# Transformer layer with stick-breaking and softmax attention and routed experts

A Trainium2 kernel in raw Bass, and a series of changes to it. Each change is traced through the code, then its result is given.

The kernel is one block of five hand-written engine programs, ordered only by semaphores. The sync engine streams weight chunks and expert weights; the scalar engine and GpSimd split each weight chunk into a high and a low part, so that `split_products` keeps precision in three matmuls. The tensor engine projects queries and keys for one pair of heads while it scores and combines others, first with stick-breaking weights and then with softmax weights. After the first layer norm a router picks two experts per row, and the 32 experts run through two-deep buffers (`GU`, `DN`, `hid`, `y_rows`) and a six-slot weight ring, with GpSimd gathering and scattering the rows. Extra passes run only when `n_passes` exceeds 1.

## The inputs

The reference program's inputs, by name, type and shape:

~~~text
x: float32 [1, 512, 1024]
w_in: float32 [1, 1024, 3072]
w_out: float32 [1, 1024, 1024]
rel_bias: float32 [1, 8, 257]
ln1_g: float32 [1, 1024]
ln1_b: float32 [1, 1024]
w_group: float32 [1, 1024, 4]
b_group: float32 [1, 4]
w_expert: float32 [1, 4, 1024, 8]
b_expert: float32 [1, 4, 8]
w_gate: float32 [1, 4, 8, 1024, 256]
w_up: float32 [1, 4, 8, 1024, 256]
w_down: float32 [1, 4, 8, 256, 1024]
ln2_g: float32 [1, 1024]
ln2_b: float32 [1, 1024]
~~~

## The kernel

This version passes the check below. Parts that the changes do not touch are left out, as marked.

~~~python
from contextlib import ExitStack
import concourse.bass as bass
from concourse import mybir
F32 = mybir.dt.float32
F32R = mybir.dt.float32r
BF16 = mybir.dt.bfloat16
I32 = mybir.dt.int32
ALU = mybir.AluOpType
ACT = mybir.ActivationFunctionType
AX = mybir.AxisListType
P = 128
NEG = -1e30
BIG = 64.0
FAR = 1 << 20
LN_EPS = 1e-5
ds = bass.ds
def build(nc, x, w_in, w_out, rel_bias, ln1_g, ln1_b, w_group, b_group, w_expert, b_expert,
          w_gate, w_up, w_down, ln2_g, ln2_b, out):
    DEPTH, D, _ = w_in.shape
    S = x.shape[1]
    T = S // P
    KD = D // P
    DH = 64
    D_SB = D // 2
    PAIRS_SB = D_SB // P
    PAIRS = D // P
    HEADS_CA = rel_bias.shape[1]
    REL = rel_bias.shape[2]
    CLIP = REL // 2
    G = w_group.shape[2]
    EG = w_expert.shape[3]
    E = G * EG
    F = w_gate.shape[4]
    FB = F // P
    ALPHA = (2.0 * DEPTH) ** 0.25
    SCALE = DH ** -0.5
    SLOTS = 64
    RING = 6
    EXPERT_ROUNDS = E // RING
    XES = 3
    assert RING % XES == 0 and RING % 2 == 0
    assert DEPTH == 1 and T == 4 and KD == 8 and E == 32 and FB == 2 and PAIRS_SB == 4
    CHUNKS_V = KD
    FIRST_QK = CHUNKS_V
    FIRST_OUT = FIRST_QK + 2 * PAIRS
    CHUNKS = FIRST_OUT + KD
    UNITS = T
    W = [(b + 1) * P for b in range(T)]
    h_dram = nc.dram_tensor("h_rows", [S, D], F32).ap()
    y_dram = nc.dram_tensor("expert_rows", [2 * S, D], F32).ap()
    LINE = S + P - 1
    line_dram = nc.dram_tensor("bias_lines", [HEADS_CA, P, LINE], F32).ap()
    with ExitStack() as ctx:
        base = (nc.sbuf_base + 63) // 64 * 64
        top = [base]
        def at(name, shape, dt, offset):
            return nc.alloc_sbuf_tensor_at(name, shape, dt, offset=offset)
        def size(shape, dt):
            n = 2 if dt == BF16 else 4
            for d in shape[1:]:
                n *= d
            return (n + 31) // 32 * 32
        def sb(name, shape, dt=F32):
            t = at(name, shape, dt, top[0])
            top[0] += size(shape, dt)
            return t
        def sem(name):
            return ctx.enter_context(nc.semaphore(name))
# ... lines 69 to 138 left out
        Z = sb("Z", [P, 2, 2, S])
        L = sb("L", [P, 2, 2, S])
        R = sb("R", [P, 2, S])
# ... lines 142 to 159 left out
        SLOT = (2 * KD * F + FB * D) * 4
# ... lines 161 to 178 left out
        bank = ctx.enter_context(nc.psum_tensor("bank", [P, 8, 512], F32))
        SC = bank[:, 0:2, :]
        TR = [bank[:, 2, :], bank[:, 3, :]]
        PQ, PK = bank[:, 4, :], bank[:, 5, :]
        PV = bank[:, 6, :]
        YT = bank[:, 7, :]
        XE = bank[:, 6, :].rearrange("p (c s) -> p c s", c=KD)
        GU = [bank[:, 4 + i, 0:2 * FB * SLOTS].rearrange("p (j s) -> p j s", s=SLOTS) for i in range(2)]
        DN = [bank[:, 2 * i:2 * i + 2, :] for i in range(2)]
# ... lines 188 to 241 left out
        def everywhere(row, n):
            return bass.AP(row.tensor, row.offset, [[0, P], [1, n]])
        def unit(i, o):
            return UNITS * i + o
        slot0_uses = (E + RING - 1) // RING
        STICK, SOFT = "stick-breaking", "softmax"
        ORDER = list(range(T - 1, -1, -1))
        CREDIT_TR, CREDIT_WT, CREDIT_PV = 2, 1, 1
        CREDIT_WLOG, CREDIT_SCAN, CREDIT_Z = 2, 1, 1
        block = ctx.enter_context(nc.Block())
        @block.sync
        def _(sp):
            for t in range(T):
                sp.dma_start(hx[:, t, :], x_v[:, t, :]).then_inc(s_x[t], 16)
            def chunk_free(n):
                if not isinstance(n, int) or n >= 2:
                    sp.wait_ge(s_hi, n - 1)
                    sp.wait_ge(s_lo, n - 1)
# ... lines 260 to 291 left out
            def expert_matrix(r, e, which):
                one = slice(e, e + 1) if isinstance(e, int) else ds(e, 1)
                if which == 0:
                    sp.dma_start(gate_w[r][:, :, :].rearrange("p c f -> p (c f)"),
                                 w_gate_v[:, one, :].rearrange("p e n -> p (e n)")).then_inc(s_gate_w[r], 16)
                elif which == 1:
                    sp.dma_start(up_w[r][:, :, :].rearrange("p c f -> p (c f)"),
                                 w_up_v[:, one, :].rearrange("p e n -> p (e n)")).then_inc(s_up_w[r], 16)
                else:
                    sp.dma_start(down_w[r][:, :, :],
                                 w_down_v[:, one, :, :].rearrange("p e b d -> p (e b) d")).then_inc(s_down_w[r], 16)
            def expert_weights(r, e):
                for which in range(3):
                    expert_matrix(r, e, which)
            for n in range(FIRST_OUT, CHUNKS):
# ... lines 307 to 309 left out
                if done == 0:
                    sp.wait_ge(s_pk, PAIRS)
                    sp.wait_ge(s_pv[1], PAIRS * UNITS + CREDIT_PV)
                    sp.wait_ge(s_yt, PAIRS + 1)
# ... lines 314 to 323 left out
            expert_weights(5, 5)
            def one_before(r, round_):
                sp.wait_ge(s_gate_w[(r - 1) % RING], 16 * round_ + (16 if r >= 1 else 0))
                sp.nop(nofuse=True)
            def refill(r, e):
                sp.wait_ge(s_gu, e + (1 - RING))
                sp.nop(nofuse=True)
                expert_matrix(r, e, 0)
                expert_matrix(r, e, 1)
                sp.wait_ge(s_dn, e + (1 - RING))
                sp.nop(nofuse=True)
                expert_matrix(r, e, 2)
# ... lines 336 to 364 left out
        def _(pool):
# ... lines 366 to 371 left out
            pool.affine_select(out=causal[:, (T - 1) * P:], in_=causal[:, (T - 1) * P:], compare_op=ALU.is_gt,
                               fill=NEG, base=0, pattern=[[-1, P]], channel_multiplier=1).then_inc(s_mask, 1)
            pool.memset(ones[:, :], 1.0).then_inc(s_const, 1)
            pool.iota(iota_i[:, :], pattern=[[1, SLOTS]], base=0, channel_multiplier=0).then_inc(s_const, 1)
# ... lines 376 to 381 left out
            def low_part(n, slot):
                pool.wait_ge(s_hi, n + 1)
                nc.gpsimd.tensor_tensor(w_lo[:, slot, :], raw[:, slot, :], w_hi[:, slot, :].bitcast(F32),
                                        ALU.subtract).then_inc(s_lo, 1)
            for n in range(FIRST_QK + 4):
                low_part(n, n % 2)
            def relu(i, o):
                b = ORDER[o]
                u = unit(i, o)
                pool.wait_ge(s_z, u + 1 + CREDIT_Z)
                pool.wait_ge(s_scan, u + CREDIT_SCAN)
                pool.nop(nofuse=True)
                nc.gpsimd.tensor_scalar(R[:, :, 0:W[b]], Z[:, b % 2, :, 0:W[b]], 0.0, None,
                                        ALU.max).then_inc(s_relu, 1)
# ... lines 396 to 404 left out
            def shifted(n, vector=shift):
                t = n % T
                pool.wait_ge(s_gain, n + 1)
                nc.gpsimd.tensor_tensor(hx[:, t, :], hx[:, t, :], vector[:, :], ALU.add).then_inc(s_h, 1)
# ... lines 409 to 416 left out
            def get(a, n, e):
                nc.gpsimd.tensor_copy(idx_get[:, a:a + 1], idx_all[:, 0, ds(e, 1)]).then_inc(s_gidx, 1)
                pool.wait_ge(s_gidx, n + 1)
                pool.nop(nofuse=True)
                pool.indirect_dma_start(
                    out=xe[:, a, :], out_offset=None, in_=h_dram,
                    in_offset=bass.IndirectOffsetOnAxis(ap=idx_get[:, a:a + 1], axis=0), bounds_check=S - 1,
                    oob_is_err=False).then_inc(s_get[a], 16)
            def put(q, n, e):
                nc.gpsimd.tensor_copy(idx_put[:, q:q + 1], idx_all[:, 1, ds(e, 1)]).then_inc(s_pidx, 1)
                pool.wait_ge(s_pidx, n + 1)
                pool.wait_ge(s_yd, n + 1)
                pool.nop(nofuse=True)
                pool.indirect_dma_start(
                    out=y_dram, out_offset=bass.IndirectOffsetOnAxis(ap=idx_put[:, q:q + 1], axis=0),
                    in_=y_rows[0:SLOTS, q, :], in_offset=None, bounds_check=2 * S - 1,
                    oob_is_err=False).then_inc(s_put[q], 16)
            for n in range(XES):
                get(n, n, n)
            def get_again(a, n):
                pool.wait_ge(s_xeT, n - XES + 1)
                pool.nop(nofuse=True)
                get(a, n, n)
            def step(n, r, use, more=True):
                if more:
                    get_again((r + 1) % XES, n + XES + 1)
                if not isinstance(n, int) or n >= 2:
                    pool.wait_ge(s_put[r % 2], 16 * use)
                    pool.nop(nofuse=True)
                put(r % 2, n, n)
# ... lines 447 to 454 left out
            for q in range(2):
                pool.wait_ge(s_put[q], 16 * (E // 2))
            pool.wait_ge(s_passes, 1)
            n_passes = pool.value_load(passes_i[0:1, 0:1], min_val=0, max_val=S // SLOTS)
            with pool.If(n_passes > 1):
                with pool.Fori(1, n_passes) as ps:
                    pool.wait_ge(s_idx, ps + 1)
                    pool.nop(nofuse=True)
                    with pool.Fori(0, E) as e:
                        n = E * ps + e
                        get(0, n, e)
                        put(0, n, e)
                        pool.wait_ge(s_put[0], 16 * n + (16 - 8 * E))
                        pool.nop(nofuse=True)
            with pool.Else():
# ... lines 470 to 475 left out
        def _(act):
# ... lines 477 to 486 left out
            act.sem_inc(s_yTl, 1)
            def high_part(n, slot, use, used=None):
                act.wait_ge(s_raw[slot], 16 * use + 16)
                if used is not None:
                    act.wait_ge(*used)
                    act.wait_ge(s_lo, n - 1)
                nc.scalar.activation(w_hi[:, slot, :], raw[:, slot, :], ACT.Copy).then_inc(s_hi, 1)
            def turned_x(c):
                act.wait_ge(s_xT, c + 1)
                nc.scalar.activation(xT_hi[:, c, :], bank[:, c, :], ACT.Copy).then_inc(s_xTh, 1)
# ... lines 497 to 512 left out
            def k_high(i):
                act.wait_ge(s_pk, i + 1)
                if not isinstance(i, int) or i > 0:
                    act.wait_ge(s_sc, unit(i, 0))
                for h in range(2):
                    for half in range(2):
                        ins = nc.scalar.activation(k_hi[half * DH:(half + 1) * DH, h, :],
                                                   PK[h * DH:(h + 1) * DH, :], ACT.Copy)
                    ins.then_inc(s_khi, 1)
            def q_high(i):
                act.wait_ge(s_pq, i + 1)
                for h in range(2):
                    own = slice(h * DH, (h + 1) * DH)
                    ins = nc.scalar.activation(q_both[own, h, :], PQ[own, :], ACT.Copy, scale=SCALE)
                ins.then_inc(s_qhi, 1)
            k_high(0)
            high_part(FIRST_QK + 2, 0, FIRST_QK // 2 + 1, (s_pk, 1))
            q_high(0)
            high_part(FIRST_QK + 3, 1, FIRST_QK // 2 + 1, (s_pq, 1))
            def weights_out(i, o, h=0):
                b, u = ORDER[o], unit(i, o)
                act.wait_ge(s_tr[h], u + 1 + CREDIT_TR)
                act.wait_ge(s_pv[h], u + CREDIT_PV)
                nc.scalar.activation(wT[:, h, 0:W[b]], TR[h][:, 0:W[b]], ACT.Copy).then_inc(s_wT[h], 1)
            def softplus(i, o):
                b, u = ORDER[o], unit(i, o)
                z, l = Z[:, b % 2, :, 0:W[b]], L[:, b % 2, :, 0:W[b]]
                act.wait_ge(s_z, u + 1 + CREDIT_Z)
                act.wait_ge(s_wlog, u + 1)
                nc.scalar.activation(l, z, ACT.Abs).then_inc(s_abs, 1)
                act.wait_ge(s_abs, u + 1)
                nc.scalar.activation(l, l, ACT.Exp, scale=-1.0).then_inc(s_exp, 1)
                act.wait_ge(s_exp, u + 1)
                nc.scalar.activation(l, l, ACT.Ln, bias=1.0).then_inc(s_ln, 1)
            def weights(i, o):
                b, u = ORDER[o], unit(i, o)
                z = Z[:, b % 2, :, 0:W[b]]
                act.wait_ge(s_wlog, u + 1 + CREDIT_WLOG)
                nc.scalar.activation(z, z, ACT.Exp).then_inc(s_p, 1)
            def soft_weights(i, o):
                b, u = ORDER[o], unit(i, o)
                act.wait_ge(s_nmx, u - UNITS * PAIRS_SB + 1)
                for h in range(2):
                    z = Z[:, b % 2, h, 0:W[b]]
                    ins = nc.scalar.activation(z, z, ACT.Exp, bias=nnear[:, b % 2, h:h + 1],
                                               accum_out=psumd[:, b % 2, h:h + 1])
                ins.then_inc(s_p, 1)
            def pair(i, kind, before):
                last = i + (-1)
# ... lines 562 to 599 left out
            def centre(n):
                t = n % T
                act.wait_ge(s_mean, n + 1)
                nc.scalar.activation(hx[:, t, :], hx[:, t, :], ACT.Identity, bias=nmean[:, n:n + 1]
                                     ).then_inc(s_centred, 1)
                act.wait_ge(s_centred, n + 1)
                if n % T >= 2:
                    act.wait_ge(s_sq, n - 1)
                nc.scalar.activation(squares[:, t % 2, :], hx[:, t, :], ACT.Square,
                                     accum_out=row_sq[:, n:n + 1]).then_inc(s_sq, 1)
            def root(n):
                act.wait_ge(s_sq, n + 1)
                nc.scalar.activation(std[:, n:n + 1], row_sq[:, n:n + 1], ACT.Sqrt, bias=eps[:, 0:1], scale=1.0 / D
                                     ).then_inc(s_sqrt, 1)
            def centre_and_root(first):
                for n in range(first, first + T):
                    centre(n)
                    root(n)
# ... lines 618 to 629 left out
            for t in range(T):
                nc.scalar.activation(hx[:, t, :], hx[:, t, :], ACT.Copy, scale=ALPHA).then_inc(s_scaled, 1)
            def down_high(n, r, use):
                act.wait_ge(s_down_w[r], 16 * use + 16)
                if not isinstance(n, int) or n >= 1:
                    act.wait_ge(s_dn, n)
                else:
                    act.wait_ge(s_h, T)
                nc.scalar.activation(down_hi[:, :, :], down_w[r][:, :, :], ACT.Copy).then_inc(s_dhi, 1)
            def silu(q, n):
                act.wait_ge(s_gu, n + 1)
                if not isinstance(n, int) or n >= 2:
                    act.wait_ge(s_prod, n - 1)
                nc.scalar.activation(silu_g[:, q, :, :], GU[q][:, 0:FB, :], ACT.Silu).then_inc(s_silu, 1)
            def rows_low(q, n, put_uses):
                act.wait_ge(s_dn, n + 1)
                if not isinstance(n, int) or n >= 2:
                    act.wait_ge(s_put[q], 16 * put_uses)
                nc.scalar.activation(y_rows[0:SLOTS, q, :].rearrange("p (j n) -> p j n", j=2),
                                     DN[q][SLOTS:2 * SLOTS, :, :], ACT.Copy).then_inc(s_ya, 1)
            def step(n, r, q, use, put_uses, more=True):
                if more:
                    silu(1 - q, n + 1)
                    down_high(n + 1, r, use)
                rows_low(q, n, put_uses)
            act.wait_ge(s_scaled, T)
            down_high(0, 0, 0)
            silu(0, 0)
            for n in range(RING):
                step(n, (n + 1) % RING, n % 2, (n + 1) // RING, n // 2)
            with act.Fori(1, EXPERT_ROUNDS) as rd:
                for r in range(RING):
                    step(rd * RING + r, (r + 1) % RING, r % 2, rd + (r + 1) // RING, rd * (RING // 2) + r // 2)
            for n in range(RING * EXPERT_ROUNDS, E):
                step(n, (n + 1) % RING, n % 2, (n + 1) // RING, n // 2, more=n + 1 < E)
            act.wait_ge(s_passes, 1)
            n_passes = act.value_load(passes_i[0:1, 0:1], min_val=0, max_val=S // SLOTS)
            with act.If(n_passes > 1):
                with act.Fori(1, n_passes) as ps:
                    with act.Fori(0, E) as e:
                        n = E * ps + e
                        down_high(n, 0, n - E + slot0_uses)
                        silu(0, n)
                        rows_low(0, n, n + (-E // 2))
# ... lines 674 to 677 left out
        def _(dve):
# ... lines 679 to 688 left out
            nc.vector.memset(bias[0:P // 2, :, S - P // 2:], NEG).then_inc(s_bmask, 1)
            dve.wait_ge(s_const, 2)
            nc.vector.tensor_copy(iota_f[:, :], iota_i[:, :]).then_inc(s_bmask, 1)
            dve.wait_ge(s_bmask, 2)
            nc.vector.tensor_scalar(iota_big[:, :], iota_f[:, 0:EG], BIG, None, ALU.add).then_inc(s_bmask, 1)
            dve.wait_ge(s_const, 4)
            nc.vector.tensor_copy(ids_f[:, :, :, :], ids_i[:, :, :, :]).then_inc(s_bmask, 1)
            dve.wait_ge(s_vused, CHUNKS_V)
            for b in (5, 1, 3, 7):
                nc.vector.tensor_copy(values[:, b % 4, (b // 4) * D_SB:(b // 4 + 1) * D_SB], bank[:, b, :]
                                      ).then_inc(s_vout_d, 1)
            def q_out(i):
                dve.wait_ge(s_qhi, i + 1)
                for h in range(2):
                    own, other = slice(h * DH, (h + 1) * DH), slice((1 - h) * DH, (2 - h) * DH)
                    ins = nc.vector.scalar_tensor_tensor(out=q_both[other, h, :], in0=PQ[own, :], scalar=SCALE,
                                                         in1=q_both[own, h, :].bitcast(F32), op0=ALU.mult,
                                                         op1=ALU.subtract)
                ins.then_inc(s_q, 1)
            def k_out(i):
                for h in range(2):
                    dve.wait_ge(s_khi, 2 * i + (h + 1))
                    own = slice(h * DH, (h + 1) * DH)
                    for half in range(2):
                        ins = nc.vector.tensor_tensor(k_lo[half * DH:(half + 1) * DH, h, :], PK[own, :],
                                                      k_hi[own, h, :].bitcast(F32), ALU.subtract)
                ins.then_inc(s_k, 1)
            k_out(0)
            q_out(0)
            def weights_out(i, o, h=1):
                b, u = ORDER[o], unit(i, o)
                dve.wait_ge(s_tr[h], u + 1 + CREDIT_TR)
                dve.wait_ge(s_pv[h], u + CREDIT_PV)
                nc.vector.tensor_copy(wT[:, h, 0:W[b]], TR[h][:, 0:W[b]]).then_inc(s_wT[h], 1)
            def z_free(u):
                dve.wait_ge(s_tr[1], u + 1)
            def masked(i, o):
                b, u = ORDER[o], unit(i, o)
                dve.wait_ge(s_sc, u + 1)
                z_free(u)
                nc.vector.tensor_tensor(Z[:, b % 2, :, 0:W[b]], SC[:, :, 0:W[b]],
                                        causal[:, S - W[b]:].unsqueeze(1).broadcast_to([P, 2, W[b]]),
                                        ALU.add).then_inc(s_z, 1)
            def later_sum(i, o):
                b, u = ORDER[o], unit(i, o)
                dve.wait_ge(s_ln, u + 1)
                dve.wait_ge(s_relu, u + 1)
                for h in range(2):
                    l, r = L[:, b % 2, h, 0:W[b]][:, ::-1], R[:, h, 0:W[b]][:, ::-1]
                    ins = nc.vector.tensor_tensor_scan(l, l, r, 0.0, ALU.add, ALU.add)
                ins.then_inc(s_scan, 1)
                dve.wait_ge(s_scan, u + 1 + CREDIT_SCAN)
                z = Z[:, b % 2, :, 0:W[b]]
                nc.vector.tensor_tensor(z, z, L[:, b % 2, :, 0:W[b]], ALU.subtract).then_inc(s_wlog, 1)
            def y_out(i, kind):
# ... lines 744 to 748 left out
                else:
                    dve.wait_ge(s_inv, unit(i + 1, 0) - first_u)
                    nc.vector.tensor_tensor(y_pair[:, :, :].rearrange("p t (h d) -> p t h d", h=2),
                                            PV.rearrange("p (t h d) -> p t h d", t=T, h=2),
                                            pinv[:, :, :].unsqueeze(3).broadcast_to([P, T, 2, DH]),
                                            ALU.mult).then_inc(s_y, 1)
            def pair_out(i):
                dve.wait_ge(s_yt, i + 2)
                nc.vector.tensor_scalar(yT_hi[:, ds(i, 1), :].rearrange("p c s -> p (c s)"), YT, 1.0, None,
                                        ALU.mult).then_inc(s_yTh, 1)
                dve.wait_ge(s_yTh, i + 1)
                nc.vector.tensor_tensor(yT_lo[:, ds(i, 1), :].rearrange("p c s -> p (c s)"), YT,
                                        yT_hi[:, ds(i, 1), :].rearrange("p c s -> p (c s)").bitcast(F32),
                                        ALU.subtract).then_inc(s_yTl, 1)
# ... lines 763 to 776 left out
            def inverse(i, o):
                b, u = ORDER[o], unit(i, o)
                if o == 0:
                    dve.wait_ge(s_y, i + 1)
                dve.wait_ge(s_p, u + 1)
                nc.vector.reciprocal(pinv[:, b, :], psumd[:, b % 2, :]).then_inc(s_inv, 1)
# ... lines 783 to 829 left out
            def mean(n):
                dve.wait_ge(s_res, n + 1)
                nc.vector.tensor_scalar(nmean[:, n:n + 1], row_sum[:, n:n + 1], -1.0 / D, None, ALU.mult
                                        ).then_inc(s_mean, 1)
            def scaled(n, vector=gain):
                t = n % T
                dve.wait_ge(s_sqrt, n + 1)
                nc.vector.reciprocal(rstd[:, n:n + 1], std[:, n:n + 1]).then_inc(s_rstd, 1)
                dve.wait_ge(s_rstd, n + 1)
                nc.vector.scalar_tensor_tensor(out=hx[:, t, :], in0=hx[:, t, :], scalar=rstd[:, n:n + 1],
                                               in1=vector[:, :], op0=ALU.mult, op1=ALU.mult).then_inc(s_gain, 1)
            dve.wait_ge(s_vec, 32)
            for t in range(T):
                dve.wait_ge(s_mix, t + 1)
                nc.vector.scalar_tensor_tensor(out=hx[:, t, :], in0=hx[:, t, :], scalar=ALPHA,
                                               in1=bank[:, 2 * t:2 * t + 2, :].rearrange("p b n -> p (b n)"),
                                               op0=ALU.mult, op1=ALU.add, accum_out=row_sum[:, t:t + 1]
                                               ).then_inc(s_res, 1)
                mean(t)
                if t >= 2:
                    scaled(t - 2)
            def half_hT(t):
                dve.wait_ge(s_hT, t + 1)
                nc.vector.tensor_copy(hT[:, KD // 2:, t * P:(t + 1) * P],
                                      bank[:, 2 * t + 1, :].rearrange("p (c s) -> p c s", c=KD // 2)
                                      ).then_inc(s_hTe_dve, 1)
            scaled(T - 2)
            half_hT(0)
            scaled(T - 1)
            for t in range(1, T):
                half_hT(t)
            steps = [0]
            def then(ins):
                steps[0] += 1
                ins.then_inc(s_route, 1)
                dve.wait_ge(s_route, steps[0])
            def across(a, n):
                return a.unsqueeze(2).broadcast_to([P, T, n])
            def iota(n):
                return iota_f[:, 0:n].unsqueeze(1).broadcast_to([P, T, n])
            def first_max(values_, best, index, n):
                then(nc.vector.tensor_tensor(same[:, :, 0:n], values_, across(best, n), ALU.is_equal))
                then(nc.vector.scalar_tensor_tensor(
                    out=cand[:, :, 0:n], in0=same[:, :, 0:n], scalar=-BIG,
                    in1=iota_big[:, 0:n].unsqueeze(1).broadcast_to([P, T, n]), op0=ALU.mult, op1=ALU.add))
                then(nc.vector.tensor_reduce(index, cand[:, :, 0:n], AX.X, ALU.min))
            dve.wait_ge(s_logit, T)
            dve.wait_ge(s_rw, 16 * (3 + G))
            LG = bank[:, 0, 0:T * (G + E)].rearrange("p (t n) -> p t n", t=T)
# ... lines 879 to 912 left out
            RK = bank[:, 1, 0:T * E].rearrange("p (t e) -> p t e", t=T)
# ... lines 914 to 942 left out
            def step(q, n):
                dve.wait_ge(s_xeT, n + 1)
                wait_gu(n)
                nc.vector.tensor_copy(xeT[:, q, :, :], XE).then_inc(s_xeTs, 1)
            def wait_gu(n):
                if not isinstance(n, int) or n >= 2:
                    dve.wait_ge(s_gu, n - 1)
            def finish(q, n):
                dve.wait_ge(s_silu, n + 1)
                if not isinstance(n, int) or n >= 2:
                    dve.wait_ge(s_dn, n - 1)
                nc.vector.tensor_tensor(hid[:, q, :, :], silu_g[:, q, :, :], GU[q][:, FB:, :], ALU.mult
                                        ).then_inc(s_prod, 1)
                dve.wait_ge(s_prod, n + 1)
                nc.vector.tensor_scalar(hid_both[:, q, :, 0:SLOTS], hid[:, q, :, :], 1.0, None, ALU.mult
                                        ).then_inc(s_hid_hi, 1)
                dve.wait_ge(s_hid_hi, n + 1)
                nc.vector.tensor_tensor(hid_both[:, q, :, SLOTS:], hid[:, q, :, :],
                                        hid_both[:, q, :, 0:SLOTS].bitcast(F32), ALU.subtract).then_inc(s_hid, 1)
            def down_low(n, r):
                dve.wait_ge(s_dhi, n + 1)
                nc.vector.tensor_tensor(down_lo[r][:, :, :], down_w[r][:, :, :], down_hi[:, :, :].bitcast(F32),
                                        ALU.subtract).then_inc(s_dlo, 1)
            def rows_out(q, n):
                dve.wait_ge(s_ya, n + 1)
                rows = y_rows[0:SLOTS, q, :].rearrange("p (j n) -> p j n", j=2)
                nc.vector.tensor_tensor(rows, rows, DN[q][0:SLOTS, :, :], ALU.add).then_inc(s_yd, 1)
            def expert_step(n, r, q, left=2):
                if left >= 1:
                    finish(1 - q, n + 1)
                if left >= 2:
                    step(q, n + 2)
                if left >= 1:
                    down_low(n + 1, r)
                rows_out(q, n)
            step(0, 0)
            down_low(0, 0)
            step(1, 1)
            finish(0, 0)
            for n in range(RING):
                expert_step(n, (n + 1) % RING, n % 2)
            with dve.Fori(1, EXPERT_ROUNDS) as rd:
                for r in range(RING):
                    expert_step(rd * RING + r, (r + 1) % RING, r % 2)
            for n in range(RING * EXPERT_ROUNDS, E):
                expert_step(n, (n + 1) % RING, n % 2, left=E - 1 - n)
            n_passes = dve.value_load(passes_i[0:1, 0:1], min_val=0, max_val=S // SLOTS)
            with dve.If(n_passes > 1):
                with dve.Fori(1, n_passes) as ps:
                    dve.wait_ge(s_put[0], 16 * E * ps + (-8 * E))
                    dve.wait_ge(s_put[1], 16 * (E // 2))
                    nc.vector.tensor_scalar(rank[:, :, :], rank[:, :, :], float(-SLOTS), None, ALU.add
                                            ).then_inc(s_lower, 1)
                    dve.wait_ge(s_lower, ps)
                    fill_slots(ps)
                    with dve.Fori(0, E) as e:
                        n = E * ps + e
                        step(0, n)
                        down_low(n, 0)
                        finish(0, n)
                        rows_out(0, n)
            with dve.Else():
                dve.nop(nofuse=True)
            dve.wait_ge(s_scaled, T)
            dve.wait_ge(s_vec2, 32)
            for t in range(T):
                dve.wait_ge(s_first[t], 32)
                n = T + t
                nc.vector.scalar_tensor_tensor(out=hx[:, t, :], in0=first_y[:, t, :], scalar=gate[:, 0, t:t + 1],
                                               in1=hx[:, t, :], op0=ALU.mult, op1=ALU.add).then_inc(s_res1, 1)
                dve.wait_ge(s_res1, t + 1)
                nc.vector.scalar_tensor_tensor(out=hx[:, t, :], in0=second_y[:, t, :], scalar=gate[:, 1, t:t + 1],
                                               in1=hx[:, t, :], op0=ALU.mult, op1=ALU.add,
                                               accum_out=row_sum[:, n:n + 1]).then_inc(s_res, 1)
                mean(n)
# ... lines 1018 to 1021 left out
        def _(pe):
# ... lines 1023 to 1029 left out
            def split_products(dst, a_hi, a_lo, b_hi, b_lo, start, stop):
                nc.tensor.matmul(dst, a_hi, b_hi, start=start, stop=False)
                nc.tensor.matmul(dst, a_lo, b_hi, start=False, stop=False)
                return nc.tensor.matmul(dst, a_hi, b_lo, start=False, stop=stop)
            for c in range(KD):
                pe.wait_ge(s_lo, c + 1)
                for g in range(2):
                    for t in range(T):
                        if c == 0:
                            pe.wait_ge(s_xTl, 4 * g + t + 1)
                        a = slice(t * P, (t + 1) * P)
                        n = slice(g * D_SB, (g + 1) * D_SB)
                        mm = split_products(bank[:, 4 * g + t, :], xT_hi[:, c, a], xT_lo[:, c, a],
                                            w_hi[:, c % 2, n], w_lo[:, c % 2, n], c == 0, c == KD - 1)
                mm.then_inc(s_vused, 1)
            def project(dst, n, slot, cs, done):
                if cs.start == 0:
                    pe.wait_ge(s_lo, n + 1)
                for c in range(KD)[cs]:
                    w = slice(c * P, (c + 1) * P)
                    mm = split_products(dst, w_hi[:, slot, w], w_lo[:, slot, w], xT_hi[:, c, :], xT_lo[:, c, :],
                                        c == 0, c == KD - 1)
                if cs.stop == KD:
                    mm.then_inc(done, 1)
            def project_q(i, part):
                if part == 0 and not (isinstance(i, int) and i == 0):
                    pe.wait_ge(s_q, i)
                project(PQ, FIRST_QK + 1 + 2 * i, 1, slice(2 * part, 2 * part + 2), s_pq)
            def project_k(i, part):
                if part == 0 and not (isinstance(i, int) and i == 0):
                    pe.wait_ge(s_k, i)
                project(PK, FIRST_QK + 2 * i, 0, slice(2 * part, 2 * part + 2), s_pk)
            def scores(i, o):
                b, u = ORDER[o], unit(i, o)
                if o == 0:
                    pe.wait_ge(s_q, i + 1)
                    pe.wait_ge(s_k, i + 1)
                pe.wait_ge(s_z, u + CREDIT_Z)
                for h in range(2):
                    q = q_both[:, h, b * P:(b + 1) * P]
                    nc.tensor.matmul(SC[:, h, 0:W[b]], q, k_hi[:, h, 0:W[b]], start=True, stop=False)
                    mm = nc.tensor.matmul(SC[:, h, 0:W[b]], q, k_lo[:, h, 0:W[b]], start=False, stop=True)
                mm.then_inc(s_sc, 1)
            def turn(i, o):
                b, u = ORDER[o], unit(i, o)
                pe.wait_ge(s_p, u + 1)
                for h in range(2):
                    pe.wait_ge(s_wT[h], u + CREDIT_WT)
                    for j in range(b + 1):
                        keys = slice(j * P, (j + 1) * P)
                        mm = nc.tensor.transpose(TR[h][:, keys], Z[:, b % 2, h, keys], ident[:, :])
                    mm.then_inc(s_tr[h], 1)
            def combine(i, o):
                b, u = ORDER[o], unit(i, o)
                if o == 0:
                    pe.wait_ge(s_y, i + 1)
                for h in range(2):
                    pe.wait_ge(s_wT[h], u + 1 + CREDIT_WT)
                    for j in range(b + 1):
                        v = values[:, j, ds(i * P + h * DH, DH)] if not isinstance(i, int) else \
                            values[:, j, i * P + h * DH:i * P + (h + 1) * DH]
                        mm = nc.tensor.matmul(PV[:, b * P + h * DH:b * P + (h + 1) * DH],
                                              wT[:, h, j * P:(j + 1) * P], v, start=(j == 0), stop=(j == b))
                    mm.then_inc(s_pv[h], 1)
            def turn_y(i):
                pe.wait_ge(s_y, i + 2)
                pe.wait_ge(s_yTl, i + 1)
                for t in range(T):
                    mm = nc.tensor.transpose(YT[:, t * P:(t + 1) * P], y_pair[:, t, :], ident[:, :])
                mm.then_inc(s_yt, 1)
            pe.wait_ge(s_vout_a, 1)
            pe.wait_ge(s_vout_d, 1)
            for part in range(4):
                project_k(0, part)
            for part in range(4):
                project_q(0, part)
            pe.wait_ge(s_vout_a, 4)
            pe.wait_ge(s_vout_d, 4)
            def pair(i, kind, before):
                last = i + (-1)
                ahead = not isinstance(i, int) or i + 1 < PAIRS
                def fill(project_, *parts):
                    for part in parts if ahead else ():
                        project_(i + 1, part)
                scores(i, 0)
                fill(project_k, 0)
                if before:
                    turn(last, 2)
                fill(project_k, 1)
                if before:
                    turn(last, 3)
                    combine(last, 2)
                scores(i, 1)
                if before:
                    combine(last, 3)
                fill(project_k, 2, 3)
                if before:
                    turn_y(last)
                fill(project_q, 0, 1)
                turn(i, 0)
                scores(i, 2)
                fill(project_q, 2)
                scores(i, 3)
                combine(i, 0)
                turn(i, 1)
                fill(project_q, 3)
                combine(i, 1)
            pair(0, STICK, None)
            with pe.Fori(1, PAIRS_SB) as i:
                pair(i, STICK, STICK)
# ... lines 1140 to 1162 left out
            def turn_h(t):
                pe.wait_ge(s_h, t + 1)
                for c in range(KD):
                    mm = nc.tensor.transpose(bank[:, 2 * t + c // 4, c % 4 * P:(c % 4 + 1) * P], hx[:, t, c::KD],
                                             ident[:, :])
                mm.then_inc(s_hT, 1)
            def route(t):
                pe.wait_ge(s_hTe_act, t + 1)
                pe.wait_ge(s_hTe_dve, t + 1)
                for c in range(KD):
                    mm = nc.tensor.matmul(bank[:, 0, t * (G + E):(t + 1) * (G + E)], hT[:, c, t * P:(t + 1) * P],
                                          w_route[:, c, :], start=(c == 0), stop=(c == KD - 1))
                mm.then_inc(s_logit, 1)
# ... lines 1176 to 1186 left out
            for t in range(T):
                mm = nc.tensor.matmul(bank[:, 2, 0:E], ones[:, :], chosen_b[:, t, :], start=(t == 0),
                                      stop=(t == T - 1))
            mm.then_inc(s_rank, 1)
            def slots(ps):
                pe.wait_ge(s_slots, ps + 1)
                for j in range(2 * T):
                    mm = nc.tensor.matmul(bank[0:SLOTS, 7, 0:2 * E], at_rank[:, j, :],
                                          ids_at[:, j, :, :].rearrange("p c e -> p (c e)"),
                                          start=(j == 0), stop=(j == 2 * T - 1))
                mm.then_inc(s_slotted, 1)
            slots(0)
            def turn_x(a, n, use):
                pe.wait_ge(s_get[a], 16 * use + 16)
                if not isinstance(n, int) or n > 0:
                    pe.wait_ge(s_xeTs, n)
                    pe.nop(nofuse=True)
                for c in range(KD):
                    mm = nc.tensor.transpose(XE[:, c, :], xe[:, a, c::KD], ident[0:SLOTS, 0:SLOTS])
                mm.then_inc(s_xeT, 1)
            def gate_up(q, n, r, use):
                pe.wait_ge(s_xeTs, n + 1)
                if not isinstance(n, int) or n >= 2:
                    pe.wait_ge(s_prod, n - 1)
                for w, here, first in ((gate_w[r], s_gate_w[r], 0), (up_w[r], s_up_w[r], FB)):
                    pe.wait_ge(here, 16 * use + 16)
                    for b in range(FB):
                        for c in range(KD):
                            mm = nc.tensor.matmul(GU[q][:, first + b, :], w[:, c, b * P:(b + 1) * P],
                                                  xeT[:, q, c, :], start=(c == 0), stop=(c == KD - 1))
                mm.then_inc(s_gu, 1)
            def down(q, n, r):
                pe.wait_ge(s_hid, n + 1)
                pe.wait_ge(s_dlo, n + 1)
                if not isinstance(n, int) or n >= 2:
                    pe.wait_ge(s_yd, n - 1)
                for j in range(2):
                    cols = slice(j * 512, (j + 1) * 512)
                    for b in range(FB):
                        nc.tensor.matmul(DN[q][:, j, :], hid_both[:, q, b, :], down_hi[:, b, cols],
                                         start=(b == 0), stop=False)
                        mm = nc.tensor.matmul(DN[q][:, j, :], hid_both[:, q, b, :], down_lo[r][:, b, cols],
                                              start=False, stop=(b == FB - 1))
                mm.then_inc(s_dn, 1)
            pe.wait_ge(s_passes, 1)
            turn_x(0, 0, 0)
            gate_up(0, 0, 0, 0)
            turn_x(1, 1, 0)
            def expert_step(n, r, q, use, round_, left=2):
                if left >= 1:
                    gate_up(1 - q, n + 1, (r + 1) % RING, round_ + (r + 1) // RING)
                if left >= 2:
                    turn_x((r + 2) % XES, n + 2, use)
                down(q, n, r)
            for r in range(RING):
                expert_step(r, r, r % 2, (r + 2) // XES, 0)
            with pe.Fori(1, EXPERT_ROUNDS) as rd:
                for r in range(RING):
                    expert_step(rd * RING + r, r, r % 2, rd * (RING // XES) + (r + 2) // XES, rd)
            for n in range(RING * EXPERT_ROUNDS, E):
                expert_step(n, n % RING, n % 2, (n + 2) // XES, n // RING, left=E - 1 - n)
            n_passes = pe.value_load(passes_i[0:1, 0:1], min_val=0, max_val=S // SLOTS)
            with pe.If(n_passes > 1):
                with pe.Fori(1, n_passes) as ps:
                    slots(ps)
                    with pe.Fori(0, E) as e:
                        n = E * ps + e
                        turn_x(0, n, n - E + (E + XES - 1) // XES)
                        gate_up(0, n, 0, n - E + slot0_uses)
                        down(0, n, 0)
            with pe.Else():
                pe.nop(nofuse=True)
_INS = ["x", "w_in", "w_out", "rel_bias", "ln1_g", "ln1_b", "w_group", "b_group", "w_expert", "b_expert",
        "w_gate", "w_up", "w_down", "ln2_g", "ln2_b"]
def kernel(**inputs):
    import numpy as np
    import concourse.bacc as bacc
    from concourse.bass_utils import run_bass_kernel_spmd as run
    nc = bacc.Bacc("TRN2", target_bir_lowering=False, num_devices=1)
    arrays, args = {}, []
    for name in _INS:
        a = np.ascontiguousarray(inputs[name])
        arrays[f"in_{name}"] = a
        args.append(nc.dram_tensor(f"in_{name}", a.shape, F32, kind="ExternalInput").ap())
    out = nc.dram_tensor("out", arrays["in_x"].shape, F32, kind="ExternalOutput").ap()
# ... lines 1272 to 1274 left out
~~~

## The check

Each version is built for the chip and then run in the instruction-level simulator with its race detector on. The run must end, and the outputs must be finite and agree with the reference within bounds. A version can fail by a data race (a PSUM bank conflict among them), a semaphore race, a deadlock, NaN or inf, wrong values, a read of memory that it has not written, or a refusal by the build. The simulator fills memory that was never written with NaN and refuses most reads of bytes that still belong to an earlier tile.

## Change 1, to the kernel above

~~~diff
--- before.py
+++ after.py
@@ -1058,7 +1058,7 @@
             def project_k(i, part):
                 if part == 0 and not (isinstance(i, int) and i == 0):
                     pe.wait_ge(s_k, i)
-                project(PK, FIRST_QK + 2 * i, 0, slice(2 * part, 2 * part + 2), s_pk)
+                project(PK, FIRST_QK + 1 + 2 * i, 1, slice(2 * part, 2 * part + 2), s_pk)
             def scores(i, o):
                 b, u = ORDER[o], unit(i, o)
                 if o == 0:
@@ -1112,10 +1112,9 @@
                     for part in parts if ahead else ():
                         project_(i + 1, part)
                 scores(i, 0)
-                fill(project_k, 0)
                 if before:
                     turn(last, 2)
-                fill(project_k, 1)
+                fill(project_k, 0)
                 if before:
                     turn(last, 3)
                     combine(last, 2)
~~~

The change makes `project_k` read chunk `FIRST_QK + 1 + 2 * i` from slot 1, moves `fill(project_k, 0)` after `turn(last, 2)`, and takes out `fill(project_k, 1)`. Two things are to be checked: whether the slot of `w_hi` and `w_lo` that `project_k` reads holds the key weights of its pair, and whether the remaining `fill` calls accumulate all `KD` chunks into `PK` for every later pair.

`high_part(FIRST_QK + 2, 0, FIRST_QK // 2 + 1, (s_pk, 1))` refills slot 0 once `s_pk` is 1, and the call for `FIRST_QK + 3` refills slot 1 once `s_pq` is 1. `project_q` reads chunk `FIRST_QK + 1 + 2 * i` from slot 1, and `project_k` now names the same chunk and slot. Both go through `project` with the same `xT_hi` and `xT_lo`. For pair 0, where all four parts run, `PK` receives exactly the sums that `PQ` receives. `k_high` and `k_out` turn those into keys, so `scores` multiplies queries by queries.

Each part covers two of the 8 chunks, `slice(2 * part, 2 * part + 2)`. In `pair` the remaining calls are `fill(project_k, 0)` and `fill(project_k, 2, 3)`, which add chunks 0, 1 and 4 to 7. Chunks 2 and 3 never enter `PK` for a later pair. Part 3 still ends at `KD` and raises `s_pk`, so no wait notices.

The missing part is a second fault, confined to later pairs; the wrong weights spoil pair 0 already. The kernel runs to its end with wrong attention output.

Verdict: it gives wrong values.

Result: the version gave wrong values.

~~~text
output 0 (1, 512, 1024): relative error 2.841e-01 (under 2e-2 is asked for); farthest at (0, 57, 671): -7.277022838592529 for 8.551889419555664
~~~

## Change 2, to the kernel above

This one passes the check and is taken as given; a later change starts from it.

~~~diff
--- before.py
+++ after.py
@@ -990,7 +990,6 @@
             with dve.If(n_passes > 1):
                 with dve.Fori(1, n_passes) as ps:
                     dve.wait_ge(s_put[0], 16 * E * ps + (-8 * E))
-                    dve.wait_ge(s_put[1], 16 * (E // 2))
                     nc.vector.tensor_scalar(rank[:, :, :], rank[:, :, :], float(-SLOTS), None, ALU.add
                                             ).then_inc(s_lower, 1)
                     dve.wait_ge(s_lower, ps)
@@ -1112,14 +1111,14 @@
                     for part in parts if ahead else ():
                         project_(i + 1, part)
                 scores(i, 0)
-                fill(project_k, 0)
                 if before:
                     turn(last, 2)
-                fill(project_k, 1)
+                fill(project_k, 0)
                 if before:
                     turn(last, 3)
                     combine(last, 2)
                 scores(i, 1)
+                fill(project_k, 1)
                 if before:
                     combine(last, 3)
                 fill(project_k, 2, 3)
~~~

## Change 3, to the kernel above

~~~diff
--- before.py
+++ after.py
@@ -649,8 +649,8 @@
                                      DN[q][SLOTS:2 * SLOTS, :, :], ACT.Copy).then_inc(s_ya, 1)
             def step(n, r, q, use, put_uses, more=True):
                 if more:
+                    down_high(n + 1, r, use)
                     silu(1 - q, n + 1)
-                    down_high(n + 1, r, use)
                 rows_low(q, n, put_uses)
             act.wait_ge(s_scaled, T)
             down_high(0, 0, 0)
@@ -968,12 +968,11 @@
                 rows = y_rows[0:SLOTS, q, :].rearrange("p (j n) -> p j n", j=2)
                 nc.vector.tensor_tensor(rows, rows, DN[q][0:SLOTS, :, :], ALU.add).then_inc(s_yd, 1)
             def expert_step(n, r, q, left=2):
-                if left >= 1:
-                    finish(1 - q, n + 1)
                 if left >= 2:
                     step(q, n + 2)
                 if left >= 1:
                     down_low(n + 1, r)
+                    finish(1 - q, n + 1)
                 rows_out(q, n)
             step(0, 0)
             down_low(0, 0)
@@ -1204,16 +1203,21 @@
                 for c in range(KD):
                     mm = nc.tensor.transpose(XE[:, c, :], xe[:, a, c::KD], ident[0:SLOTS, 0:SLOTS])
                 mm.then_inc(s_xeT, 1)
-            def gate_up(q, n, r, use):
+            def gate_products(q, n, r, use):
+                pe.wait_ge(s_gate_w[r], 16 * use + 16)
                 pe.wait_ge(s_xeTs, n + 1)
                 if not isinstance(n, int) or n >= 2:
                     pe.wait_ge(s_prod, n - 1)
-                for w, here, first in ((gate_w[r], s_gate_w[r], 0), (up_w[r], s_up_w[r], FB)):
-                    pe.wait_ge(here, 16 * use + 16)
-                    for b in range(FB):
-                        for c in range(KD):
-                            mm = nc.tensor.matmul(GU[q][:, first + b, :], w[:, c, b * P:(b + 1) * P],
-                                                  xeT[:, q, c, :], start=(c == 0), stop=(c == KD - 1))
+                for b in range(FB):
+                    for c in range(KD):
+                        nc.tensor.matmul(GU[q][:, b, :], gate_w[r][:, c, b * P:(b + 1) * P], xeT[:, q, c, :],
+                                         start=(c == 0), stop=(c == KD - 1))
+            def up_products(q, n, r, use):
+                pe.wait_ge(s_up_w[r], 16 * use + 16)
+                for b in range(FB):
+                    for c in range(KD):
+                        mm = nc.tensor.matmul(GU[q][:, FB + b, :], up_w[r][:, c, b * P:(b + 1) * P],
+                                              xeT[:, q, c, :], start=(c == 0), stop=(c == KD - 1))
                 mm.then_inc(s_gu, 1)
             def down(q, n, r):
                 pe.wait_ge(s_hid, n + 1)
@@ -1230,14 +1234,18 @@
                 mm.then_inc(s_dn, 1)
             pe.wait_ge(s_passes, 1)
             turn_x(0, 0, 0)
-            gate_up(0, 0, 0, 0)
+            gate_products(0, 0, 0, 0)
+            up_products(0, 0, 0, 0)
             turn_x(1, 1, 0)
             def expert_step(n, r, q, use, round_, left=2):
+                ahead = (1 - q, n + 1, (r + 1) % RING, round_ + (r + 1) // RING)
                 if left >= 1:
-                    gate_up(1 - q, n + 1, (r + 1) % RING, round_ + (r + 1) // RING)
+                    gate_products(*ahead)
                 if left >= 2:
                     turn_x((r + 2) % XES, n + 2, use)
                 down(q, n, r)
+                if left >= 1:
+                    up_products(*ahead)
             for r in range(RING):
                 expert_step(r, r, r % 2, (r + 2) // XES, 0)
             with pe.Fori(1, EXPERT_ROUNDS) as rd:
@@ -1252,7 +1260,8 @@
                     with pe.Fori(0, E) as e:
                         n = E * ps + e
                         turn_x(0, n, n - E + (E + XES - 1) // XES)
-                        gate_up(0, n, 0, n - E + slot0_uses)
+                        gate_products(0, n, 0, n - E + slot0_uses)
+                        up_products(0, n, 0, n - E + slot0_uses)
                         down(0, n, 0)
             with pe.Else():
                 pe.nop(nofuse=True)
~~~

The change splits `gate_up` into `gate_products` and `up_products`, issues the latter after `down` in `expert_step`, and places `down_high` before `silu` and `finish` after `down_low`. Two things are to be checked: whether the waits on `s_dn`, `s_gu`, `s_dhi` and `s_hid` form no cycle across the three engines, and whether `GU[q]` holds both complete products when `s_gu` rises.

In `expert_step(n, ...)` PE issues `gate_products` for `n + 1`, `turn_x` for `n + 2`, `down(q, n, r)`, then `up_products`. `down` needs `s_hid` and `s_dlo` at `n + 1` and `s_yd` at `n - 1`, which DVE supplies in earlier steps. `s_dn` at `n + 1` frees `down_high(n + 1, r, use)`, and `s_gu` at `n + 2` frees `silu(1 - q, n + 1)`. DVE's `step(q, n + 2)` needs that `turn_x` and `s_gu` at `n + 1`, which PE's step before raises; `down_low` needs `s_dhi` from `down_high`, `finish` needs `s_silu`, and `rows_out` needs `s_ya`. Every wait names a call already free to run, so no circle closes.

`GU[1 - q]` lies in one of banks 4 and 5; between its halves PE writes only bank 6 and banks 0 to 3. The `start` of an up block clears written bits over the bank, but the PSUM page of the Trainium skill says that data stays, and the gate sums are complete. `s_gu` rides on the last up matmul, and matmuls complete in program order. `wait_gu(n + 3)` awaits `s_gu` at `n + 2`, so `xeT[:, 1 - q, :, :]` outlasts both halves.

Verdict: it passes the check.

Result: the version passed the check.

## Change 4, to the kernel above

~~~diff
--- before.py
+++ after.py
@@ -698,6 +698,11 @@
                 nc.vector.tensor_copy(values[:, b % 4, (b // 4) * D_SB:(b // 4 + 1) * D_SB], bank[:, b, :]
                                       ).then_inc(s_vout_d, 1)
             def q_out(i):
+                dve.wait_ge(s_pq, i + 1)
+                for h in range(2):
+                    own = slice(h * DH, (h + 1) * DH)
+                    ins = nc.vector.tensor_scalar(q_both[own, h, :], PQ[own, :], SCALE, None, ALU.mult)
+                ins.then_inc(s_qhi, 1)
                 dve.wait_ge(s_qhi, i + 1)
                 for h in range(2):
                     own, other = slice(h * DH, (h + 1) * DH), slice((1 - h) * DH, (2 - h) * DH)
@@ -706,8 +711,8 @@
                                                          op1=ALU.subtract)
                 ins.then_inc(s_q, 1)
             def k_out(i):
+                dve.wait_ge(s_khi, i + 1)
                 for h in range(2):
-                    dve.wait_ge(s_khi, 2 * i + (h + 1))
                     own = slice(h * DH, (h + 1) * DH)
                     for half in range(2):
                         ins = nc.vector.tensor_tensor(k_lo[half * DH:(half + 1) * DH, h, :], PK[own, :],
~~~

The change has `q_out` write the scaled `PQ` into `q_both` and increment `s_qhi`, and gives `k_out` one wait for `s_khi` at `i + 1` in place of one per head. Two things are to be checked: whether writes to `q_both` by `q_out` and `q_high` are ordered and `s_qhi` counts them correctly, and whether that `s_khi` value covers both heads of `k_hi`.

`q_high` on ACT waits for `s_pq` at `i + 1`, copies `PQ[own, :]` into `q_both[own, h, :]` and raises `s_qhi`. The new loop in `q_out` waits for the same `s_pq` value, writes the same places and raises `s_qhi` too. Neither waits for the other, both read bank 4 in the same partitions, and `s_qhi` rises by two per pair against a wait that counts one. This is a fault, but DVE calls `k_out(0)` before `q_out(0)`.

`k_high` increments `s_khi` once per head, after that head's two copies, so pair 0 brings it to 2. `k_out(0)` now waits for 1, which covers head 0 only. At `h = 1` DVE reads `PK[own, :]`, partitions 64 to 127 of bank 5, and `k_hi[own, h, :]`, while ACT may still be reading the same partitions of bank 5 to fill `k_hi` for that head. No wait orders the two.

The PSUM page of the Trainium skill counts two engines' reads of one bank and quadrant at once as a collision, and `k_lo` may also be taken from an unwritten `k_hi`. The race is met here, ahead of `q_both`.

Verdict: it fails with a data race.

Result: the version failed with a data race.

~~~text
PsumBankConflict: PSUM bank conflict (core 0): DVE READ(bank) and the earlier Activation READ(bank) both use PSUM bank 5, partitions 64-95, and nothing orders them: the earlier instruction is Activation instruction #26 and engine DVE is only synchronized with Activation instructions through #24. Two engines may not access one 2048-byte PSUM bank within the same 32-partition quadrant at the same time, reads included and whether or not their bytes overlap (here partitions 64-127 on Activation and 64-127 on DVE): the bank is one single-ported RAM per partition and the hardware does not arbitrate. On trn2 the NEFF runs to completion and NRT reports TRAINIUM_NC_ERROR_TYPE_PSUM_COLLISION (NRT_EXEC_COMPLETED_WITH_ERR, code 1004), a colliding read can return corrupted data and a colliding Activation or DVE write is mostly dropped; measured for every pairing of a PE write, an Activation read or write and a DVE read or write in one block, clean across quadrants and across banks. Order the two with a semaphore wait, or put them on different banks. (neuron-cc's scheduler fences such pairs, in a pass concourse does not run; Tile serializes the accesses to each PSUM bank.)
[cut]
~~~

## Change 5, on top of change 2

~~~diff
--- before.py
+++ after.py
@@ -848,16 +848,13 @@
                 mean(t)
                 if t >= 2:
                     scaled(t - 2)
-            def half_hT(t):
+            scaled(T - 2)
+            scaled(T - 1)
+            for t in range(T):
                 dve.wait_ge(s_hT, t + 1)
                 nc.vector.tensor_copy(hT[:, KD // 2:, t * P:(t + 1) * P],
                                       bank[:, 2 * t + 1, :].rearrange("p (c s) -> p c s", c=KD // 2)
                                       ).then_inc(s_hTe_dve, 1)
-            scaled(T - 2)
-            half_hT(0)
-            scaled(T - 1)
-            for t in range(1, T):
-                half_hT(t)
             steps = [0]
             def then(ins):
                 steps[0] += 1
~~~

The change dissolves `half_hT` into a loop that makes all the vector engine's `hT` copies after `scaled(T - 1)`, where the first copy formerly preceded that call. Two things are to be checked: whether `scaled(T - 1)` can obtain `s_sqrt` without any engine first needing `s_hTe_dve`, and whether each `bank[:, 2 * t + 1, :]` keeps its transposed rows until its copy has read them.

When DVE enters `scaled(T - 1)` it has issued `mean(3)`, which raises `s_mean` to 4, and `scaled(T - 2)` has already seen `s_sqrt` at 3. ACT is therefore past `root(2)` in the loop of `centre_and_root`. What remains is `centre(3)`, which needs `s_mean` at 4, `s_centred` at 4 and `s_sq` at 2, and `root(3)`, which needs `s_sq` at 4. ACT raises the last three itself. `s_hTe_dve` is awaited in `route`, on PE, and no link of this chain passes through `route`. `s_sqrt` reaches 4, and the copies follow.

`turn_h(t)` writes banks `2 * t` and `2 * t + 1`, so four calls fill eight different banks and none overwrites another's rows. `route(t)` writes bank 0 only, after `s_hTe_dve` reaches `t + 1`. The copies run in the same order of `t` and raise `s_hTe_dve` to 4. `s_logit` reaches `T` only after four `route` calls, hence after four copies, and DVE's routing code waits for it. A delayed copy holds `route` back without losing its rows.

Verdict: it passes the check.

Result: the version passed the check.

## Change 6, on top of change 5

~~~diff
--- before.py
+++ after.py
@@ -848,9 +848,7 @@
                 mean(t)
                 if t >= 2:
                     scaled(t - 2)
-            scaled(T - 2)
-            scaled(T - 1)
-            for t in range(T):
+            def half_hT(t):
                 dve.wait_ge(s_hT, t + 1)
                 nc.vector.tensor_copy(hT[:, KD // 2:, t * P:(t + 1) * P],
                                       bank[:, 2 * t + 1, :].rearrange("p (c s) -> p c s", c=KD // 2)
@@ -1050,7 +1048,7 @@
             def project_q(i, part):
                 if part == 0 and not (isinstance(i, int) and i == 0):
                     pe.wait_ge(s_q, i)
-                project(PQ, FIRST_QK + 1 + 2 * i, 1, slice(2 * part, 2 * part + 2), s_pq)
+                project(PQ, FIRST_QK + 2 * i, 0, slice(2 * part, 2 * part + 2), s_pq)
             def project_k(i, part):
                 if part == 0 and not (isinstance(i, int) and i == 0):
                     pe.wait_ge(s_k, i)
@@ -1108,14 +1106,14 @@
                     for part in parts if ahead else ():
                         project_(i + 1, part)
                 scores(i, 0)
+                fill(project_k, 0)
                 if before:
                     turn(last, 2)
-                fill(project_k, 0)
+                fill(project_k, 1)
                 if before:
                     turn(last, 3)
                     combine(last, 2)
                 scores(i, 1)
-                fill(project_k, 1)
                 if before:
                     combine(last, 3)
                 fill(project_k, 2, 3)
~~~

The change replaces the last two `scaled` calls and the `hT` copy loop with a definition of `half_hT`, points `project_q` at chunk `FIRST_QK + 2 * i` in slot 0, and issues the first `project_k` parts earlier. Two things are to be checked: whether `s_gain` and `s_hTe_dve` reach the counts `shifted` and `route` await, and whether `project_q` reads its pair's query weights.

The DVE loop calls `scaled(t - 2)` for `t` of 2 and 3, which brings `s_gain` to 2. The calls for `T - 2` and `T - 1` are gone, and `half_hT` is defined but never called. `shifted(2)` waits for `s_gain` at 3 and `route(0)` for `s_hTe_dve` at 1, while DVE goes on to wait for `s_logit` at 4, which needs `route`. That is a deadlock in the first layer norm, after all attention.

`project_q(0, part)` now reads chunk `FIRST_QK` from slot 0, the chunk `project_k(0, part)` uses, so `PQ` would hold key rows. It also reads too late. `s_pk` becomes 1 with the last matmul of `project_k(0, 3)`. ACT's `high_part(FIRST_QK + 2, 0, FIRST_QK // 2 + 1, (s_pk, 1))` waits for that and for `s_lo` at 9, which is `low_part` of chunk 8, then writes `w_hi[:, 0, :]`. PE meanwhile runs `project_q(0, 0)` over the same `w_hi[:, 0, :]`.

None of ACT's waits up to that write depends on `s_pq`, so write and reads are unordered. This race stands in pair 0's projections, ahead of the deadlock.

Verdict: it fails with a data race.

Result: the version failed with a data race.

~~~text
RaceCondition: Single-core race (core 0)
WRITE(w_hi_124) without proper synchronization with prior op READ(w_hi_124) which is PE instruction #251, but this WRITE is only synchronized with PE instructions through #248.
Prior Instruction I-3100 :  PE Matmult out=[dt.float32@bank_set+2048:[[4096, 128], [1, 512]]] in=[dt.float32r@xT_lo_112_set:[[4096, 128], [1, 512]], dt.float32r@w_hi_124_set:[[2048, 128], [1, 128]]] start_tensor_calc=False stop_tensor_calc=False tile_size=(128, 128) tile_position=(0, 0) 
Current Instruction I-1228 : ACT Activation wait:S[s_lo]>=9 out=[dt.float32r@w_hi_124_set:[[2048, 128], [1, 1024]]] in=[dt.float32@raw_123_set:[[2048, 128], [1, 1024]], 0, 1, 0] func=ActivationFunctionType.Copy  update:S[s_hi]++1
~~~
